# A change to a kernel

A Trainium2 kernel in raw Bass. Each change is traced through the code before it is run; then its result is given, and at the end why.

## The inputs

From the reference program:

~~~python
D_MODEL = 1024
BATCH = 1
SEQ = 2048
DEPTH = 2
N_A_LAYERS = DEPTH // 2
N_B_LAYERS = DEPTH - N_A_LAYERS
A_HEADS = 8
A_DK = 128
A_DV = 128
A_QK = A_HEADS * A_DK
A_V = A_HEADS * A_DV
A_CONV = 4
A_CONV_CH = 2 * A_QK + A_V
A_CHUNK = 64
A_IN = 2 * A_QK + 2 * A_V + 2 * A_HEADS
B_HEADS = 16
B_DH = 64
B_W = B_HEADS * B_DH
B_BLOCK = 128
B_IN = 2 * B_W
KV_IN = 2 * B_W + B_HEADS
NORM_EPS = 1e-6
kernel_name = "yoco_gdn_fox_sandwich_adaln"
_drawn_inputs = setup_inputs
def setup_inputs(seed: int = 0) -> dict:
    key = jax.random.key(seed)
    ks = iter(jax.random.split(key, 40))
    D = D_MODEL
    na, nb = N_A_LAYERS, N_B_LAYERS
    def nrm(shape, scale):
        return scale * jax.random.normal(next(ks), shape, jnp.float32)
    x = nrm((BATCH, SEQ, D), 1.0)
    c = nrm((BATCH, D), 1.0)
    a_mod_w = nrm((na, D, 3 * D), 0.5 * D ** -0.5)
    a_mod_b = nrm((na, 3 * D), 0.02)
    a_pre_g = 1.0 + nrm((na, D), 0.05)
    a_post_g = 1.0 + nrm((na, D), 0.05)
    a_w_in = nrm((na, D, A_IN), D ** -0.5)
    a_conv_w = nrm((na, A_CONV, A_CONV_CH), A_CONV ** -0.5)
    a_a_log = jnp.log(jax.random.uniform(next(ks), (na, A_HEADS), jnp.float32, 1.0, 16.0))
    dt = jnp.exp(jax.random.uniform(next(ks), (na, A_HEADS), jnp.float32, math.log(1e-3), math.log(0.1)))
    a_dt_bias = dt + jnp.log(-jnp.expm1(-dt))
    a_o_gain = 1.0 + nrm((na, A_DV), 0.05)
    a_w_out = nrm((na, A_V, D), A_V ** -0.5)
    kv_mod_w = nrm((D, 2 * D), 0.5 * D ** -0.5)
    kv_mod_b = nrm((2 * D,), 0.02)
    kv_norm_g = 1.0 + nrm((D,), 0.05)
    kv_w = jnp.concatenate([nrm((D, 2 * B_W), D ** -0.5), nrm((D, B_HEADS), 0.1 * D ** -0.5)], axis=1)
    kv_b_f = jax.random.uniform(next(ks), (B_HEADS,), jnp.float32, 1.0, 6.0)
    b_mod_w = nrm((nb, D, 3 * D), 0.5 * D ** -0.5)
    b_mod_b = nrm((nb, 3 * D), 0.02)
    b_pre_g = 1.0 + nrm((nb, D), 0.05)
    b_post_g = 1.0 + nrm((nb, D), 0.05)
    b_w_in = nrm((nb, D, B_IN), D ** -0.5)
    b_w_out = nrm((nb, B_W, D), B_W ** -0.5)
    return {"x": x, "c": c,
            "a_mod_w": a_mod_w, "a_mod_b": a_mod_b, "a_pre_g": a_pre_g, "a_post_g": a_post_g,
            "a_w_in": a_w_in, "a_conv_w": a_conv_w, "a_a_log": a_a_log, "a_dt_bias": a_dt_bias,
            "a_o_gain": a_o_gain, "a_w_out": a_w_out,
            "kv_mod_w": kv_mod_w, "kv_mod_b": kv_mod_b, "kv_norm_g": kv_norm_g, "kv_w": kv_w,
            "kv_b_f": kv_b_f,
            "b_mod_w": b_mod_w, "b_mod_b": b_mod_b, "b_pre_g": b_pre_g, "b_post_g": b_post_g,
            "b_w_in": b_w_in, "b_w_out": b_w_out}
def setup_inputs(seed=0):
    import zlib
    import numpy as np
    out = dict(_drawn_inputs(seed))
    spreads = {}
    factors = {'a_post_g': 3.306,
     'a_o_gain': 3.317,
     'kv_mod_b': 3.79,
     'kv_norm_g': 4.288,
     'b_mod_b': 2.873,
     'b_pre_g': 3.5,
     'b_post_g': 3.694}
    for name, (base, spread) in spreads.items():
        noise = np.random.default_rng([zlib.crc32(name.encode()), seed]).standard_normal(out[name].shape)
        drawn = base * np.exp(spread * noise) if base else spread * noise
        out[name] = __import__('jax').numpy.asarray(drawn.astype(out[name].dtype))
    for name, factor in factors.items():
        out[name] = (out[name] * factor).astype(out[name].dtype)
    return out
~~~

## The kernel

This version passes the check below. Parts that the changes do not touch are left out, as marked.

~~~python
import itertools
import math
from contextlib import ExitStack
import concourse.bass as bass
from concourse import mybir
F32 = mybir.dt.float32
F32R = mybir.dt.float32r
BF16 = mybir.dt.bfloat16
U8 = mybir.dt.uint8
ALU = mybir.AluOpType
ACT = mybir.ActivationFunctionType
AX = mybir.AxisListType
P = 128
D = 1024
KC = D // P
SEQ = 2048
BLK = 512
NB = SEQ // BLK
# ... lines 19 to 21 left out
DH = 64
EPS = 1e-6
BIG = 1.0e30
class Stage:
# ... lines 26 to 38 left out
    def sem(self, name):
        self.sems.append(self.nc.alloc_semaphore(f"{self.name}_{name}"))
        return self.sems[-1]
    def pool_sem(self, name):
        return self.nc.alloc_semaphore(f"{self.name}_{name}")
# ... lines 44 to 47 left out
        self.eng, self.sem, self.base, self.n = eng, sem, 0, 0
# ... lines 49 to 118 left out
        ins = nc.tensor.matmul(out, w_low[:, k], h_high[:, k], start=False, stop=k == KC - 1)
    return ins
class Mark:
    def __init__(self, st, name, per=1):
        self.sem, self.per = st.sem(name), per
    def done(self, ins):
        return ins.then_inc(self.sem, 1)
    def wait(self, eng, rnd, part=0):
        if rnd >= 0:
            eng.wait_ge(self.sem, rnd * self.per + part + 1)
# ... lines 129 to 135 left out
def group(g):
    return slice(g * HG, (g + 1) * HG)
# ... lines 138 to 141 left out
def deltanet_projection(nc, x, c_cols, mods, s_mod, a_pre_g, a_w_in, a_conv_w, gate_cols, s_qkv, s_z, s_abT, s_G, s_cols, s_qh, s_PT, s_D,
                        s_X, s_B5, s_B6):
    QK, V = 2 * AH, AH
    QW, QS = D // 4, P // 4
    TILES = QK + 2 * V
    FIRST = QK + 2
# ... lines 148 to 152 left out
    def step(T, n):
        return (T - FIRST) * NB + n
    with Stage(nc, "pa") as st:
# ... lines 156 to 168 left out
        Bd, X, prod = st.sb("Bd", [P, SB, SB]), st.sb("X", [P, SB, SB]), st.sb("prod", [P, 15 * 16])
# ... lines 170 to 218 left out
        def _(sp):
# ... lines 220 to 270 left out
            def store_blocks(c):
                b_ok.wait(sp, c, 1)
                for b in range(4):
                    rows = slice(b * SB, (b + 1) * SB)
# ... lines 275 to 277 left out
                sp.dma_start(s_B6[:, c], B[DH:P, :, 0:DH]).then_inc(m_stored, 16)
# ... lines 279 to 393 left out
        def _(pe):
            def passes(n, slot):
                at = slice(n * BLK, (n + 1) * BLK)
# ... lines 397 to 484 left out
        def _(dve):
# ... lines 486 to 578 left out
            def solve_part(b, part):
                cuts = (1, 7, 14, 22, SB - 1)
                if part == 0:
                    begun.wait(dve, b)
                for m in range(cuts[part], cuts[part + 1]):
                    eliminate(m)
                if part == 3:
# ... lines 586 to 602 left out
            def make(n):
                for m in range(n * KC, (n + 1) * KC):
                    t, k, at = hs[m % 4], m % KC, slice(n * BLK, (n + 1) * BLK)
# ... lines 606 to 623 left out
            for T in range(TILES + 1):
                for n in range(NB):
# ... lines 626 to 641 left out
                    for at, b in SOLVE_AT.items():
# ... lines 643 to 645 left out
        def _(act):
# ... lines 647 to 676 left out
            def root_x(n):
# ... lines 678 to 682 left out
                at = slice(4 * n, 4 * (n + 1))
# ... lines 684 to 754 left out
class Event:
    def __init__(self, st, name, per=2, credit=0):
        self.sem, self.per, self.credit = st.sem(name), per, credit
    def wait(self, eng, rnd, part, back=0):
        value = rnd * self.per + (part + 1 + self.credit - back * self.per)
        assert not isinstance(value, int) or value > 0
        eng.wait_ge(self.sem, value)
    def done(self, ins):
        return ins.then_inc(self.sem, 1)
# ... lines 764 to 766 left out
def delta_rule(nc, s_qkv, s_z, s_cols, s_qh, s_PT, s_X, s_B5, s_B6, o_gain, s_uT):
    C = P
    with Stage(nc, "dr") as st:
# ... lines 770 to 772 left out
        mask4, mask2 = st.sb("mask4", [P, 4, SB]), st.sb("mask2", [P, 2, DH])
# ... lines 774 to 779 left out
        R, VN, S, sq, rt, U = (st.sb(n, [P, AH, C]) for n in ("R", "VN", "S", "sq", "rt", "U"))
# ... lines 781 to 796 left out
        def _(sp):
            def load_m(c):
                m, arrived = M[c % 2], m_in[c % 2]
                for par in range(2):
                    rows, pairs = slice(par * DH, (par + 1) * DH), group(par)
# ... lines 802 to 847 left out
        def _(pool):
# ... lines 849 to 858 left out
            def assemble(f):
# ... lines 860 to 871 left out
                six_ok.done(spread(four(WB6[s]), M[s][:, 5 * P:7 * P].rearrange("p (q j) -> p q j", j=DH), four(mask2), 2))
# ... lines 873 to 978 left out
        def _(dve):
# ... lines 980 to 988 left out
            for n in range(2):
                ins = v.memset(mask2[n * DH:(n + 1) * DH, n], 1.0)
# ... lines 991 to 1010 left out
            def first_corners(f):
# ... lines 1012 to 1015 left out
                for at in (0, DH):
                    ins = v.tensor_copy(R6[s][at:at + SB, :, at + SB:at + DH], merged[at + SB:at + DH, :, at + SB:at + DH])
                r6_out.done(ins)
                diag_ok.wait(dve, f)
                for par in range(2):
                    at = par * DH
                    v.tensor_copy(TT[s][0:SB, group(par), SB:DH], merged[at:at + SB, :, at:at + SB])
                    ins = v.tensor_copy(TT[s][DH:DH + SB, group(par), DH + SB:P],
                                        merged[at + SB:at + DH, :, at + SB:at + DH])
# ... lines 1025 to 1036 left out
            def second_corners(f):
                s = f % 2
                t21_ok.wait(dve, f)
                for at in (0, DH):
                    ins = v.tensor_copy(W6[s][at + SB:at + DH, :, at:at + SB],
# ... lines 1042 to 1049 left out
            def last_corners(f):
                s = f % 2
                l6_ok.wait(dve, f)
                for par in range(2):
                    at = slice(par * DH, (par + 1) * DH)
                    ins = v.tensor_copy(TT[s][0:DH, group(par), DH:P],
# ... lines 1056 to 1144 left out
def output_projection(nc, name, s_uT, w_out, s_mod, gate_at, post_g, x, x_out, s_xnT):
    WS = 4
    with Stage(nc, name) as st:
# ... lines 1148 to 1211 left out
        def project(pe, c, s, first=False):
            u_split.wait(pe, c, 0)
            out_ok.wait(pe, c, 0, back=2)
            for k in range(KC):
                if first:
                    pe.wait_ge(w_split, k + 1)
                for w, x in ((u_high, w_high), (u_high, w_low), (u_low, w_high)):
                    for half in range(2):
                        at = slice(half * BLK, (half + 1) * BLK)
# ... lines 1221 to 1311 left out
def plain_projection(nc, name, s_xnT, s_mod, gain, shift_at, scale_at, w, first_scale, s_split, second, s_second,
# ... lines 1313 to 1318 left out
    with Stage(nc, name) as st:
# ... lines 1320 to 1351 left out
        def _(sp):
# ... lines 1353 to 1357 left out
            for T in range(HALF):
                sp.wait_ge(parts_ok, T + 3)
                for a in range(2):
                    for low in range(2):
                        at = (2 * T + a) * P + (1 - low) * DH
                        sp.dma_start(s_split[at:at + DH, :], parts[a * DH:(a + 1) * DH, low].bitcast(F32)).then_inc(p_stored, 16)
# ... lines 1364 to 1513 left out
def attention(nc, s_K, s_Fp, s_V, s_Q, s_ZT, s_u2T):
    PAIRS = BH // 2
    NQ = BLK // P
    UNITS = [(p, qb) for p in range(PAIRS) for qb in (range(NB) if p == 0 else reversed(range(NB)))]
    START = [0]
    for _, qb in UNITS:
        START.append(START[-1] + 2 * (qb + 1))
    ROUNDS = START[-1]
    UNIT_OF = [u for u in range(len(UNITS)) for _ in range(START[u], START[u + 1])]
    ITEMS = [(u, h, sub, grp) for u, (_, qb) in enumerate(UNITS) for h in range(2) for sub in range(NQ) for grp in range(qb + 1)]
    FIRST = 2 * NQ
    ITEM_END = [2 * NQ * sum(qb + 1 for _, qb in UNITS[:u + 1]) for u in range(len(UNITS))]
    ROUGHS, DONE = [], FIRST
    for R in range(ROUNDS):
        due = [(ITEM_END[u] - DONE, max(START[u] - 4, 0)) for u in range(1, len(UNITS)) if ITEM_END[u] > DONE]
        take = max([-(-n // (d - R + 1)) for n, d in due if d >= R], default=0)
        ROUGHS.append(range(DONE, DONE + take))
        DONE += take
    TURN = {u: 1 + next(R for R in range(ROUNDS) if ITEM_END[u] - 1 in ROUGHS[R]) for u in range(1, len(UNITS))}
    ADDS = [1 if R == START[UNIT_OF[R]] and UNITS[UNIT_OF[R]][1] else 2 for R in range(ROUNDS)]
    ADDED = list(itertools.accumulate(ADDS))
    with Stage(nc, "at") as st:
        K1, Q1, K2, Q2 = ([st.sb(f"{n}{s}", [P, 2, SEQ], F32R) for s in range(2)] for n in ("K1", "Q1", "K2", "Q2"))
        V = [st.sb(f"V{s}", [P, NT, P]) for s in range(2)]
        Z = [st.sb(f"Z{s}", [P, SEQ]) for s in range(2)]
        ident, ident_b, ones = st.sb("ident", [P, P]), st.sb("ident_b", [P, P], BF16), st.sb("ones", [P, DH])
        mask_q, mask_k = st.sb("mask_q", [P, P], BF16), st.sb("mask_k", [P, P], BF16)
        probs = st.sb("probs", [P, 2, 2, 2, BLK])
        sum_v, sum_g = st.sb("sum_v", [P, 2, BLK]), st.sb("sum_g", [P, 2, BLK])
        partial = st.sb("partial", [P, 2, 2 * NQ, NB])
        top = st.sb("top", [P, 2, 2 * NQ])
        minus_top = st.sb("minus_top", [2 * NQ, P], F32R)
        inv, u_buf = st.sb("inv", [P, 2, BLK]), st.sb("u", [P, 2, BLK])
        logits, rough = st.ps("logits", [P, 3, BLK]), st.ps("rough", [P, 3, BLK])
# ... lines 1548 to 1552 left out
        rows_k, rows_q, rows_next = st.sem("rows_k"), st.sem("rows_q"), st.sem("rows_next")
        logits_ok, probs_ok, pv_ok, v_summed, g_summed, total_ok, logged, inv_ok, gated, u_ok = (Mark(st, n) for n in (
            "logits_ok", "probs_ok", "pv_ok", "v_summed", "g_summed", "total_ok", "logged", "inv_ok", "gated", "u_ok"))
        rough_ok, reduced, top_ok, turned_ok, minus_ok = (Mark(st, n) for n in (
            "rough_ok", "reduced", "top_ok", "turned_ok", "minus_ok"))
        block = st.block()
        ONE, TWO = 3 * 16, 5 * 16
        def ended(R, lag):
            return [u for u in range(len(UNITS)) if START[u + 1] + lag == R]
        def turned_in(R):
            return [u for u in TURN if TURN[u] == R]
        def tiles(R):
            r = R - START[UNIT_OF[R]]
            qb = UNITS[UNIT_OF[R]][1]
            return [(t, 2 * r + t, max(0, 2 * r + t - qb * NQ) * P) for t in range(2)]
        def columns(n):
            return slice(n * BLK, (n + 1) * BLK)
        @block.gpsimd
        def _(pool):
            g = nc.gpsimd
            g.memset(K1[0][DH:DH + 3, :, 0:BLK].bitcast(F32), 1.0).then_inc(rows_k, 1)
            pool.wait_ge(rows_k, 1)
            g.memset(ident_b[:, :], 0.0)
            g.memset(mask_q[:, :], 0.0)
            g.memset(mask_k[:, :], 0.0).then_inc(bits_set, 1)
# ... lines 1578 to 1580 left out
            sel(ident_b, 1.0, ALU.not_equal, -1, 1)
            sel(mask_q, -BIG, ALU.is_ge, -1, 1)
            sel(mask_k, -BIG, ALU.is_ge, 1, -1).then_inc(masks_set, 1)
            pool.wait_ge(masks_set, 1)
            g.memset(K1[0][DH:DH + 3, :, BLK:SEQ].bitcast(F32), 1.0).then_inc(rows_k, 1)
            pool.wait_ge(rows_k, 2)
            g.memset(ones[:, :], 1.0)
            g.memset(ident[:, :], 0.0).then_inc(bits_set, 1)
            pool.wait_ge(bits_set, 2)
            sel(ident, 1.0, ALU.not_equal, -1, 1).then_inc(consts, 1)
            pool.wait_ge(consts, 1)
            for x in (K1, Q1):
                g.memset(x[1][DH:DH + 3].bitcast(F32), 1.0).then_inc(rows_next, 1)
            pool.wait_ge(rows_next, 2)
            def add_up(R):
                u, n = UNIT_OF[R], ADDED[R] - ADDS[R]
                (_, _, off_a), (_, _, off_b) = tiles(R)
                xs, to = probs[:, R % 2, :, 1], sum_g[:, u % 2]
                if R == START[u]:
                    total_ok.wait(pool, u - 2)
                    if off_b:
                        probs_ok.wait(pool, 4 * R + 1)
                        g_summed.done(g.tensor_copy(to[:, 0:off_b], xs[:, 0, 0:off_b]))
                    probs_ok.wait(pool, 4 * R + 3)
                    g_summed.done(g.tensor_tensor(to[:, off_b:BLK], xs[:, 0, off_b:BLK], xs[:, 1, off_b:BLK], ALU.add))
                else:
                    for t, off in ((0, off_a), (1, off_b)):
                        probs_ok.wait(pool, 4 * R + 2 * t + 1)
                        g_summed.wait(pool, n + t - 1)
                        g_summed.done(g.tensor_tensor(to[:, off:BLK], to[:, off:BLK], xs[:, t, off:BLK], ALU.add))
            def normalize(u):
                inv_ok.wait(pool, u)
                gated.wait(pool, u)
                u_ok.done(g.tensor_tensor(u_buf[:, u % 2], u_buf[:, u % 2], inv[:, u % 2], ALU.mult))
            for R in range(ROUNDS + 3):
                for u in ended(R, 2):
                    normalize(u)
                if R < ROUNDS:
                    add_up(R)
        def sources(p, n):
            return [x[p * 2 * P:(p + 1) * 2 * P, columns(n)].rearrange("(h w d) t -> w d h t", h=2, w=2) for x in (s_K, s_Q)]
        def load_one(sp, p, n):
            for to, of in zip((K1, Q1), sources(p, n)):
                sp.dma_start(to[p % 2][0:DH, :, columns(n)].bitcast(F32), of[1]).then_inc(one_in[p % 2][n], 16)
        def load_gates(sp, p, n):
            sp.dma_start(K1[p % 2][DH:DH + 2, :, columns(n)].bitcast(F32), s_Fp[p * 2:p * 2 + 2, :, columns(n)].rearrange("h w t -> w h t"))\
              .then_inc(one_in[p % 2][n], 16)
        def load_two(sp, p, n):
            s, at, pair = p % 2, columns(n), slice(p * 2 * P, (p + 1) * 2 * P)
            queries = sources(p, n)[1]
            for to, of in ((K2[s][:, :, at].bitcast(F32), s_K[pair, at].rearrange("(h p) t -> p h t", p=P)),
                           (Q2[s][0:DH, :, at].bitcast(F32), queries[1]), (Q2[s][DH:P, :, at].bitcast(F32), queries[0]),
                           (V[s][:, n * NQ:(n + 1) * NQ], s_V[at, p * P:(p + 1) * P].rearrange("(k t) d -> t k d", t=P)),
                           (Z[s][:, at], s_ZT[p * P:(p + 1) * P, at])):
                sp.dma_start(to, of).then_inc(two_in[s][n], 16)
        @block.sync
        def _(sp):
            for n in range(NB):
                load_one(sp, 0, n)
                if n < 2:
                    sp.wait_ge(rows_k, n + 1)
                load_gates(sp, 0, n)
                if n:
                    load_two(sp, 0, n - 1)
            load_two(sp, 0, NB - 1)
            for n in range(NB):
                load_one(sp, 1, n)
            sp.wait_ge(rows_next, 2)
            for n in range(NB):
                load_gates(sp, 1, n)
            for n in range(NB):
                load_two(sp, 1, n)
            for u, (p, qb) in enumerate(UNITS):
                fetch = [] if p + 2 >= PAIRS else [qb] if p else reversed(range(NB)) if qb == NB - 1 else []
                for n in fetch:
                    gated.wait(sp, u)
                    for part in (load_one, load_gates, load_two):
                        part(sp, p + 2, n)
                u_ok.wait(sp, u)
                sp.dma_start(s_u2T[p * P:(p + 1) * P, columns(qb)], u_buf[:, u % 2]).then_inc(u_stored[u % 2], 16)
            for s in range(2):
                sp.wait_ge(u_stored[s], 16 * (len(UNITS) // 2))
# ... lines 1663 to 1668 stand in the diff
                    for n in range(qb + 1):
                        pe.wait_ge(one_in[p % 2][n], (p // 2 + 1) * ONE)
                width = BLK if grp < qb else (sub + 1) * P
                q_at = slice(qb * BLK + sub * P, qb * BLK + (sub + 1) * P)
                reduced.wait(pe, j - 3)
# ... lines 1674 to 1692 stand in the diff
                if R == START[u]:
                    gated.wait(pe, u - 1)
                probs_ok.wait(pe, 4 * R + 3)
                for t, kb, off in tiles(R):
                    for h in range(2):
                        at = slice(h * DH, (h + 1) * DH)
                        ins = nc.tensor.matmul(o[at, off:BLK], V[p % 2][:, kb, at], probs[:, R % 2, t, h, off:BLK],
                                               start=kb == 0, stop=kb == NQ * (qb + 1) - 1)
                pv_ok.done(ins)
            def free_total(u, turned):
                logged.wait(pe, u)
                minus_ok.wait(pe, turned)
            def sum_tiles(u, turned):
                v_summed.wait(pe, ADDED[START[u + 1] - 1] - 1)
                g_summed.wait(pe, ADDED[START[u + 1] - 1] - 1)
                free_total(u - 1, turned)
                for h, x in enumerate((sum_v, sum_g)):
                    ins = nc.tensor.matmul(total[h * DH:(h + 1) * DH], ones[:, :], x[:, u % 2], start=True, stop=True)
                total_ok.done(ins)
            def turn_top(u, summed):
                top_ok.wait(pe, u)
                free_total(summed, u - 1)
                turned_ok.done(nc.tensor.transpose(total[0:2 * NQ, 0:P], top[:, u % 2], ident[:, :]))
            pe.wait_ge(masks_set, 1)
# ... lines 1717 to 1722 stand in the diff
            for R in range(ROUNDS + 2):
                if R < ROUNDS:
                    u, items = UNIT_OF[R], ROUGHS[R]
                    p, qb = UNITS[u]
                    if R == START[u]:
# ... lines 1728 to 1741 stand in the diff
                    sum_values(R - 1)
                for turned in turned_in(R):
                    turn_top(turned, summed)
        @block.vector
        def _(dve):
            v = nc.vector
            v.memset(Q1[0][DH:DH + 3, :, 0:BLK].bitcast(F32), 1.0).then_inc(rows_q, 1)
            v.memset(Q1[0][DH:DH + 3, :, BLK:SEQ].bitcast(F32), 1.0).then_inc(rows_q, 1)
            def reduce(j):
                u, h, sub, grp = ITEMS[j]
                qb = UNITS[u][1]
                width = BLK if grp < qb else (sub + 1) * P
                if j == 0 or ITEMS[j - 1][0] != u:
                    top_ok.wait(dve, u - 2)
                rough_ok.wait(dve, j)
                reduced.done(v.tensor_reduce(partial[:, u % 2, h * NQ + sub, grp:grp + 1], rough[:, j % 3, 0:width], AX.X, ALU.max))
                if j == ITEM_END[u] - 1:
                    reduced.wait(dve, j)
                    turned_ok.wait(dve, u - 2)
                    top_ok.done(v.tensor_reduce(top[:, u % 2], partial[:, u % 2, :, 0:qb + 1], AX.X, ALU.max))
            def first_two(R):
                u = UNIT_OF[R]
                off = tiles(R)[1][2]
                xs, to = probs[:, R % 2, :, 0], sum_v[:, u % 2]
                total_ok.wait(dve, u - 2)
                if off:
                    probs_ok.wait(dve, 4 * R)
                    v_summed.done(v.tensor_copy(to[:, 0:off], xs[:, 0, 0:off]))
                probs_ok.wait(dve, 4 * R + 2)
                v_summed.done(v.tensor_tensor(to[:, off:BLK], xs[:, 0, off:BLK], xs[:, 1, off:BLK], ALU.add))
            def add_up(R, t):
                u, n = UNIT_OF[R], ADDED[R] - ADDS[R]
                off = tiles(R)[t][2]
                probs_ok.wait(dve, 4 * R + 2 * t)
                v_summed.wait(dve, n + t - 1)
                to = sum_v[:, u % 2, off:BLK]
                v_summed.done(v.tensor_tensor(to, to, probs[:, R % 2, t, 0, off:BLK], ALU.add))
            def gate(u):
                p, qb = UNITS[u]
                pv_ok.wait(dve, START[u + 1] - 1)
                dve.wait_ge(two_in[p % 2][qb], (p // 2 + 1) * TWO)
                if u >= 2:
                    dve.wait_ge(u_stored[u % 2], 16 * (u // 2))
                gated.done(v.tensor_tensor(u_buf[:, u % 2], o[:, :], Z[p % 2][:, columns(qb)], ALU.mult))
            for j in range(FIRST):
                reduce(j)
            for R in range(ROUNDS + 2):
                for u in ended(R, 1):
# ... lines 1790 to 1796 stand in the diff
                        add_up(R, 0)
                    for j in items[half:]:
                        reduce(j)
                    if first:
                        first_two(R)
                    else:
                        add_up(R, 1)
        @block.scalar
        def _(act):
            a = nc.scalar
            act.preload_act_table_set("natural_log_exp_and_others")
            def place_top(u):
                p, qb = UNITS[u]
                if u:
                    act.wait_ge(top_in, 32 * u)
                turned_ok.wait(act, u)
                minus_ok.done(a.activation(minus_top[:, :], total[0:2 * NQ, 0:P], ACT.Copy, scale=-1.0))
                minus_ok.wait(act, u)
                for h in range(2):
                    act.dma_start(Q1[p % 2][DH + 2:DH + 3, h, columns(qb)].bitcast(F32), minus_top[h * NQ:(h + 1) * NQ].bitcast(F32))\
                       .then_inc(top_in, 16)
            def invert(u):
                total_ok.wait(act, u)
                u_ok.wait(act, u - 2)
                logged.done(a.activation(inv[:, u % 2], total[:, :], ACT.Ln))
                logged.wait(act, u)
                inv_ok.done(a.activation(inv[:, u % 2], inv[:, u % 2], ACT.Exp, scale=-1.0))
            act.wait_ge(rows_q, 2)
            place_top(0)
            for R in range(ROUNDS + 2):
                if R < ROUNDS:
                    if R >= 2:
                        pv_ok.wait(act, R - 2)
                        v_summed.wait(act, ADDED[R - 2] - 1)
                        g_summed.wait(act, ADDED[R - 2] - 1)
                    for t, _, off in tiles(R):
                        for h in range(2):
                            l = 4 * R + 2 * t + h
                            logits_ok.wait(act, l)
                            probs_ok.done(a.activation(probs[:, R % 2, t, h, off:BLK], logits[:, l % 3, off:BLK], ACT.Exp))
                for u in ended(R, 1):
                    invert(u)
                for u in turned_in(R):
                    place_top(u)
_INS = ["x", "c", "a_mod_w", "a_mod_b", "a_pre_g", "a_post_g", "a_w_in", "a_conv_w", "a_a_log", "a_dt_bias",
        "a_o_gain", "a_w_out", "kv_mod_w", "kv_mod_b", "kv_norm_g", "kv_w", "kv_b_f",
        "b_mod_w", "b_mod_b", "b_pre_g", "b_post_g", "b_w_in", "b_w_out"]
def build(nc, a, out):
    dram = lambda name, shape, dt=F32: nc.dram_tensor(name, shape, dt).ap()
    s_mod = dram("s_mod", (1, 8 * D))
    mods = [(w, b, j) for w, b in ((a["a_mod_w"][0], a["a_mod_b"][0]), (a["kv_mod_w"], a["kv_mod_b"]), (a["b_mod_w"][0], a["b_mod_b"][0]))
            for j in range(w.shape[1] // D)]
    s_qkv, s_z = dram("s_qkv", (NC, P, 3 * AH, P)), dram("s_z", (NC, P, AH, P))
    s_abT, s_G, s_cols = dram("s_abT", (2 * AH, SEQ)), dram("s_G", (NC, AH, P)), dram("s_cols", (P, 4, NC * AH))
    s_qh, s_PT = dram("s_qh", (NC, P, AH, P)), dram("s_PT", (NC, P, AH, P))
    s_D, s_X = dram("s_D", (NC // 4, 4, 4, AH, SB, SB)), dram("s_X", (4, SB, NC, AH, SB))
    s_B5, s_B6 = dram("s_B5", (2, SB, NC, AH, SB)), dram("s_B6", (DH, NC, AH, DH))
    s_uT = dram("s_uT", (D, SEQ))
    deltanet_projection(nc, a["x"][0], a["c_cols"], mods, s_mod, a["a_pre_cols"], a["a_w_in"][0], a["taps"], a["gate_cols"], s_qkv, s_z, s_abT, s_G, s_cols,
                        s_qh, s_PT, s_D, s_X, s_B5, s_B6)
    delta_rule(nc, s_qkv, s_z, s_cols, s_qh, s_PT, s_X, s_B5, s_B6, a["o_gain_col"], s_uT)
    s_x1, s_xnT1 = dram("s_x1", (SEQ, D)), dram("s_xnT", (D, SEQ))
    output_projection(nc, "oa", s_uT, a["a_w_out"][0], s_mod, 2 * D, a["a_post_g"], a["x"][0], s_x1, s_xnT1)
    s_K, s_V = dram("s_K", (BH * P, SEQ)), dram("s_V", (SEQ, D))
    s_F_raw, s_F = dram("s_F_raw", (BH, SEQ)), dram("s_Fp", (BH, 2, SEQ))
    plain_projection(nc, "pk", s_xnT1, s_mod, a["kv_norm_cols"], 3 * D, 4 * D, a["kv_w"], 1.0, s_K, "by token", s_V,
                     gates=(a["kv_b_f_col"], s_F_raw))
    s_Q, s_ZT = dram("s_Q", (BH * P, SEQ)), dram("s_ZT", (D, SEQ))
    plain_projection(nc, "pb", s_xnT1, s_mod, a["b_pre_cols"], 5 * D, 6 * D, a["b_w_in"][0], DH ** -0.5, s_Q, "silu", s_ZT,
                     finish=(s_F_raw, s_F))
    s_u2T = dram("s_u2T", (D, SEQ))
    nc.disable_value_cache = True
    attention(nc, s_K, s_F, s_V, s_Q, s_ZT, s_u2T)
    nc.disable_value_cache = False
    output_projection(nc, "ob", s_u2T, a["b_w_out"][0], s_mod, 7 * D, a["b_post_g"], s_x1, out[0], None)
def kernel(**inputs):
    import numpy as np
    import concourse.bacc as bacc
    from concourse.bass_utils import run_bass_kernel_spmd
    nc = bacc.Bacc("TRN2", target_bir_lowering=False, num_devices=1)
# ... lines 1877 to 1893 left out
~~~

## The check

Each version is built for the chip and then run in the instruction-level simulator with its race detector on. The run must end, and the outputs must be finite and agree with the reference within bounds. A version can fail by a data race, a semaphore race, a deadlock, NaN or inf, wrong values, a read of memory that it has not written, or a refusal by the build. The simulator fills memory that was never written with NaN and refuses most reads of bytes that still belong to an earlier tile.

## Change 1, to the kernel above

~~~diff
--- before.py
+++ after.py
@@ -1663,6 +1663,8 @@
         @block.tensor
         def _(pe):
             def rough_logits(j):
+                if j == FIRST:
+                    pe.wait_ge(rows_q, 2)
                 u, h, sub, grp = ITEMS[j]
                 p, qb = UNITS[u]
                 if j == 0 or ITEMS[j - 1][0] != u:
@@ -1674,19 +1676,29 @@
                 bank = rough[:, j % 3]
                 ins = nc.tensor.matmul(bank[:, 0:width], Q1[p % 2][0:DH + 2, h, q_at],
                                        K1[p % 2][0:DH + 2, h, grp * BLK:grp * BLK + width], start=True, stop=grp < qb)
-                if grp == qb:
-                    ins = nc.tensor.matmul(bank[:, sub * P:width], ident_b[:, :], mask_q[:, :], start=False, stop=True)
-                rough_ok.done(ins)
-            def exact_logits(R, t, kb, off, h):
+                return ins
+            def mask_rough(j):
+                sub = ITEMS[j][2]
+                return nc.tensor.matmul(rough[:, j % 3, sub * P:(sub + 1) * P], ident_b[:, :], mask_q[:, :], start=False, stop=True)
+            def rough_done(js, ins):
+                ins.then_inc(rough_ok.sem, len(js))
+            def on_diagonal(j):
+                return ITEMS[j][3] == UNITS[ITEMS[j][0]][1]
+            def high_logits(R, t, kb, off, h):
                 p, qb = UNITS[UNIT_OF[R]]
                 l, s = 4 * R + 2 * t + h, p % 2
-                q_at, k_at = slice(qb * BLK + off, (qb + 1) * BLK), slice(kb * P, (kb + 1) * P)
                 probs_ok.wait(pe, l - 3)
-                out = logits[:, l % 3, off:BLK]
-                nc.tensor.matmul(out, K1[s][0:DH + 3, h, k_at], Q1[s][0:DH + 3, h, q_at], start=True, stop=False)
-                if kb >= qb * NQ:
-                    nc.tensor.matmul(logits[:, l % 3, off:off + P], ident_b[:, :], mask_k[:, :], start=False, stop=False)
-                logits_ok.done(nc.tensor.matmul(out, K2[s][:, h, k_at], Q2[s][:, h, q_at], start=False, stop=True))
+                nc.tensor.matmul(logits[:, l % 3, off:BLK], K1[s][0:DH + 3, h, kb * P:(kb + 1) * P],
+                                 Q1[s][0:DH + 3, h, qb * BLK + off:(qb + 1) * BLK], start=True, stop=False)
+            def mask_logits(R, t, kb, off, h):
+                if kb >= UNITS[UNIT_OF[R]][1] * NQ:
+                    nc.tensor.matmul(logits[:, (4 * R + 2 * t + h) % 3, off:off + P], ident_b[:, :], mask_k[:, :],
+                                     start=False, stop=False)
+            def cross_logits(R, t, kb, off, h):
+                p, qb = UNITS[UNIT_OF[R]]
+                l, s = 4 * R + 2 * t + h, p % 2
+                logits_ok.done(nc.tensor.matmul(logits[:, l % 3, off:BLK], K2[s][:, h, kb * P:(kb + 1) * P],
+                                                Q2[s][:, h, qb * BLK + off:(qb + 1) * BLK], start=False, stop=True))
             def sum_values(R):
                 u = UNIT_OF[R]
                 p, qb = UNITS[u]
@@ -1717,6 +1729,7 @@
             pe.wait_ge(rows_q, 1)
             for j in range(FIRST):
                 rough_logits(j)
+                rough_done([j], mask_rough(j))
             pe.wait_ge(consts, 1)
             turn_top(0, -1)
             turned, summed = 0, -1
@@ -1728,14 +1741,33 @@
                         for n in range(qb + 1):
                             pe.wait_ge(two_in[p % 2][n], (p // 2 + 1) * TWO)
                         pe.wait_ge(top_in, 32 * (u + 1))
-                    part = -(-len(items) // 4)
+                    half = -(-len(items) // 2)
                     for t, kb, off in tiles(R):
+                        mine = items[t * half:(t + 1) * half]
+                        high_logits(R, t, kb, off, 0)
+                        if not t:
+                            high_logits(R, t, kb, off, 1)
+                        for j in mine[:-2]:
+                            ins = rough_logits(j)
+                            rough_done([j], mask_rough(j) if on_diagonal(j) else ins)
+                        pending = []
+                        for j in mine[-2:]:
+                            ins = rough_logits(j)
+                            if on_diagonal(j) or pending:
+                                pending.append(j)
+                            else:
+                                rough_done([j], ins)
+                        if t:
+                            high_logits(R, t, kb, off, 1)
+                        while pending:
+                            ins = mask_rough(pending[0])
+                            upto = next((n for n in range(1, len(pending)) if on_diagonal(pending[n])), len(pending))
+                            rough_done(pending[:upto], ins)
+                            pending = pending[upto:]
                         for h in range(2):
-                            exact_logits(R, t, kb, off, h)
-                            for j in items[(2 * t + h) * part:(2 * t + h + 1) * part]:
-                                if j == FIRST:
-                                    pe.wait_ge(rows_q, 2)
-                                rough_logits(j)
+                            mask_logits(R, t, kb, off, h)
+                        for h in range(2):
+                            cross_logits(R, t, kb, off, h)
                 for summed in ended(R, 1):
                     sum_tiles(summed, turned)
                 if 1 <= R <= ROUNDS:
@@ -1790,7 +1822,7 @@
                     gate(u)
                 if R < ROUNDS:
                     items, first = ROUGHS[R], R == START[UNIT_OF[R]]
-                    half = 2 * -(-len(items) // 4)
+                    half = -(-len(items) // 2)
                     for j in items[:half]:
                         reduce(j)
                     if not first:
~~~

### Trace

1. The hunks in order.
 - `rough_logits` gains `if j == FIRST: pe.wait_ge(rows_q, 2)`.
 - `rough_logits` now returns its matmul. `mask_rough` (bf16 into `rough[:, j % 3]`), `rough_done` (adds `len(js)` to `rough_ok.sem`) and `on_diagonal` are new.
 - `exact_logits` is split into `high_logits`, `mask_logits` and `cross_logits` over `logits[:, l % 3]`.
 - The prologue over `range(FIRST)` masks every item.
 - The tensor main loop splits each round's items in two (`half`), delays masks through `pending`, and issues highs, roughs, masks and crosses in batches.
 - The vector loop changes `half` from `2 * -(-len(items) // 4)` to `-(-len(items) // 2)`.

2. Prologue: is every item of `range(FIRST)` on the diagonal? `UNITS[0]` is (0, 0), so `range(qb + 1)` gives only grp 0 and there are 2·4·1 = 8 items, equal to `FIRST = 2 * NQ`. Each has grp == qb, so each mask completes a group left open by `stop=grp < qb`. The mask spans `sub * P:(sub + 1) * P`; on the diagonal the old `width` was also `(sub + 1) * P`. Same bytes.

3. The moved `rows_q` wait. R = 0 now issues two highs first. They read `Q1[0][0:DH + 3, h, 0:512]`, covered by `pe.wait_ge(rows_q, 1)`, `one_in` for n = 0 and `top_in` ≥ 32. Item 8 is the first to touch columns 512 and up, and it still waits for 2 before its matmul. This closes.

4. `logits` banks. For round R, t = 0: l = 4R waits for probs l−3 = 4R−3, and l = 4R+1 waits for 4R−2. At t = 1: 4R+2 waits for 4R−1, and 4R+3 waits for 4R. With R = 1: l = 4, 5 use banks 1, 2; l = 6 uses bank 0; l = 7 uses bank 1 after the exp of l = 4. `logits_ok` for 4 and 5 was issued by the t = 0 crosses, so the wait in front of l = 7 can be met. Had both t = 1 highs preceded the t = 0 crosses, it could not; the code order prevents that. Each bank receives high (start), mask, cross, and no other start lands in the same bank between them, since two successive l differ mod 3. The Trainium skill on PSUM says that `first_mm` clears only its own 2 KiB bank on the quadrants written, and that matmuls land in issue order. Open groups in different banks are therefore independent.

5. Numbering of `logits_ok`: crosses are issued h = 0 then h = 1 within each t, so the increments come in order l = 4R, 4R+1, 4R+2, 4R+3, as the scalar loop `logits_ok.wait(act, l)` counts them.

6. The round sizes. `START` begins 0, 2, 6, 12, 20. At R = 0, u = 1 has 16 items due at 0, so take = 16; half = 8; t = 0 holds items 8..15. Unit 1 has qb = 1, so items alternate plain, diagonal. The last two are 14 (plain, done at once) and 15 (pending). R = 1: 12 items, half 6, unit 2 in threes; items 28 (plain) and 29 (diagonal). R = 3: 32 items due by 8 gives ceil(32/6) = 6, half 3. Items 48, 49, 50 then 51, 52, 53; 51 is diagonal and lies in `mine[:-2]`, masked immediately.

7. R = 4: ceil(26/5) = 6, items 54..59, half 3, t = 0 has 54, 55, 56. Item 55 is diagonal and 56 plain, so `pending = [55, 56]`. Is the count right? Before it `rough_ok` is 55. `upto` finds no later diagonal and gives 2, so mask 55 adds 2, giving 57. `reduce(55)` needs 56 and `reduce(56)` needs 57. The matmul of 56 was issued before mask 55 and matmuls complete in program order, so both banks are complete. With [diagonal, diagonal] `upto` is 1 and each mask adds 1. `pending[0]` is always diagonal: the list starts only at a diagonal, and each cut falls at one.

8. Is an increment of 2 on a compute instruction acceptable? The Trainium skill's overview says compute semaphores increment by 1, which describes the usual step; it names no refusal for 2. `then_inc` takes a value and the programming model says "can increment by 1". All increments of `rough_ok` come from the tensor queue, so no two sources compete. A builder check cannot be excluded, but no printed line shows one. This remains an open risk.

9. Can the delayed mask deadlock the rough ring? `reduced.wait(pe, j - 3)` for the second pending item j looks back to j−3, while the only unsignalled item is j−1. For 56 it is 53, already signalled. Pending is emptied before t ends. At t = 1 the first item looks back to an item signalled at t = 0 or earlier. Bank reuse is three deep, so pending items hold two distinct banks.

10. Vector order: `items[:half]` reduced, `add_up(R, 0)`, the rest, then `add_up(R, 1)` or `first_two`. `add_up(R, 0)` waits for probs 4R, which needs the t = 0 crosses. Those now follow all t = 0 roughs, whose reduces are exactly `items[:half]`, ahead of that add. Had vector kept the old half, R = 3 with 6 items would have given 4 there: a reduce of a t = 1 item before the add. With the new value both sides use 3. No cycle. An odd length, say 5, gives 3 and 2 on both sides; an empty range gives empty slices.

11. The wait for probs 4R inside t = 1 while a mask is pending: scalar needs `pv_ok` of R−2 (issued at the end of tensor iteration R−1) and the sums of round R−2. Vector reaches those after the reduces of R−2, all signalled earlier. At t = 1 vector may be stopped at a pending reduce, but exp 4R depends on nothing after it. Closes.

12. Round boundaries: `gate(u)` runs in vector iteration START[u+1]+1 ahead of its reduces and waits for `pv_ok` of START[u+1]−1, issued one tensor iteration earlier. `sum_values(R - 1)` at a unit start waits for `gated` u−1, which precedes that iteration's reduces. `turn_top` comes after both t loops, with all masks issued. These hold.

13. `one_in` waits now come before crosses of the same t. Could a load depend on those crosses? At steady state about 4 items per round run; with S the start of pair p+1, items of pair p+2 begin near S+9, while the last gate of pair p is in iteration S+1. The loads depend on much older rounds. Overwriting loads follow `gated`, which follows `pv_ok` and hence all high and cross reads. Row DH+2 written by `place_top` is outside the rough reads `0:DH + 2`.

14. New operand shapes equal the old ones, and rounding changes none: each bank still adds high, mask, cross in that order. The riskiest new access is the reduce of the pair (55, 56) signalled by one +2; it is closed by in-order matmul completion and `rough_done(pending[:upto], ins)`. The remaining doubt is legality of the +2. The forecast is that the version passes.

Verdict before the run: it passes the check (chance of passing: 88 in 100).

### Result

The version passed the check. It also gave the right result on a Trainium2 chip.

## Why change 1 passed

A near version failed with a data race:

~~~text
PsumBankConflict: PSUM bank conflict (core 0): DVE READ(at_rough) and the earlier PE WRITE(at_rough) both use PSUM bank 4, partitions 0-31, and nothing orders them: the earlier instruction is PE instruction #9296 and engine DVE is only synchronized with PE instructions through #9295.
Prior Instruction I-17633 :  PE Matmult out=[dt.float32@at_rough_set+640:[[1536, 128], [1, 128]]] in=[dt.bfloat16@at_mask_q_set:[[128, 128], [1, 128]], dt.bfloat16@at_ident_b_set:[[128, 128], [1, 128]]] start_tensor_calc=False stop_tensor_calc=True tile_size=(128, 128) tile_position=(0, 0)  update:S[at_rough_ok]++1
[cut]
~~~

From that version to this one (the hunks that bear on the fault; one other is left out):

~~~diff
--- before.py
+++ after.py
@@ -1677,11 +1677,12 @@
                 ins = nc.tensor.matmul(bank[:, 0:width], Q1[p % 2][0:DH + 2, h, q_at],
                                        K1[p % 2][0:DH + 2, h, grp * BLK:grp * BLK + width], start=True, stop=grp < qb)
-                if grp < qb:
-                    rough_ok.done(ins)
+                return ins
             def mask_rough(j):
-                u, h, sub, grp = ITEMS[j]
-                if grp == UNITS[u][1]:
-                    rough_ok.done(nc.tensor.matmul(rough[:, j % 3, sub * P:(sub + 1) * P], ident_b[:, :], mask_q[:, :],
-                                                   start=False, stop=True))
+                sub = ITEMS[j][2]
+                return nc.tensor.matmul(rough[:, j % 3, sub * P:(sub + 1) * P], ident_b[:, :], mask_q[:, :], start=False, stop=True)
+            def rough_done(js, ins):
+                ins.then_inc(rough_ok.sem, len(js))
+            def on_diagonal(j):
+                return ITEMS[j][3] == UNITS[ITEMS[j][0]][1]
             def high_logits(R, t, kb, off, h):
                 p, qb = UNITS[UNIT_OF[R]]
@@ -1748,12 +1749,20 @@
                             high_logits(R, t, kb, off, 1)
                         for j in mine[:-2]:
-                            rough_logits(j)
-                            mask_rough(j)
+                            ins = rough_logits(j)
+                            rough_done([j], mask_rough(j) if on_diagonal(j) else ins)
+                        pending = []
                         for j in mine[-2:]:
-                            rough_logits(j)
+                            ins = rough_logits(j)
+                            if on_diagonal(j) or pending:
+                                pending.append(j)
+                            else:
+                                rough_done([j], ins)
                         if t:
                             high_logits(R, t, kb, off, 1)
-                        for j in mine[-2:]:
-                            mask_rough(j)
+                        while pending:
+                            ins = mask_rough(pending[0])
+                            upto = next((n for n in range(1, len(pending)) if on_diagonal(pending[n])), len(pending))
+                            rough_done(pending[:upto], ins)
+                            pending = pending[upto:]
                         for h in range(2):
                             mask_logits(R, t, kb, off, h)
~~~

The change delays a diagonal item's mask until after the next item's rough matmul. `rough_ok` is only a count: `rough_ok.wait(dve, j)` asks for j + 1, whichever matmul raised it.

At R = 4 the t = 0 share is 54, 55, 56. Item 55 is diagonal and 56 is not. In the near version `if grp < qb:` let the matmul of 56 raise the count from 55 to 56, which released `reduce(55)` before the mask of 55.

The message shows this: the mask is PE instruction #9296, and DVE is ordered only through #9295. Its offset 640 is 512 + 128, bank index 1 and sub 1, which is what item 55 gives. It is also the first such pair, so it is the likely one; the message does not name the item.

In the passing version `if on_diagonal(j) or pending:` holds back 56's increment too. `rough_done(pending[:upto], ins)` then adds 2 on the mask of 55, taking the count from 55 to 57. The code sets this counting rule. The PSUM page supplies two more: matmuls complete in program order, so that mask also covers the matmul of 56, and two engines must be kept apart by bank and quadrant.

The trace in hindsight. The forecast was right. Step 7 decided it: it found the diagonal-then-plain pair (55, 56), counted 55 to 57, and tied both items to the mask of 55. Recounting gives the same round sizes 16, 12, 12, 6, 6, the halves, the bank numbers and the old half of 4 at R = 3.
Step 8 is false in "which describes the usual step": the overview lists an increment of 1 for compute semaphores among its key constraints, beside the DMA "must". Page and result disagree here, since the +2 on a matmul passed the simulator and gave right values on the chip. That settles the doubt the step left open. The trace named no second fault.

To carry over. When an item's last write is delayed past the next item's work and both raise one counting semaphore, check on a mixed pair that no later item's increment can meet the earlier item's wait; hold it back and add both on the instruction that completes the earlier item.
